# A change to a kernel

A Trainium2 kernel in raw Bass. Each change is traced through the code before it is run; then its result is given, and at the end why.

## The inputs

From the reference program:

~~~python
D_MODEL = 1024
BATCH = 1
SEQ = 128
DEPTH = 1
DEC_BATCH = 1
DEC_SEQ = 256
PAST_LEN = 128
GRID_W = 64
FOURIER_WIDTH = D_MODEL
N_FOURIER_GROUPS = 8
FOURIER_GROUP_DIM = FOURIER_WIDTH // N_FOURIER_GROUPS
N_RET_HEADS = D_MODEL // 256
RET_HEAD_DIM = 128
RET_WIDTH = N_RET_HEADS * RET_HEAD_DIM
CHUNK = 128
IN_WIDTH = FOURIER_WIDTH + 4 * RET_WIDTH + 2 * D_MODEL
N_EXPERTS = 64
N_EXPERT_GROUPS = 8
TOPK_GROUPS = 4
TOP_K = 8
EXPERT_DIM = 256
SHARED_DIM = 256
ROUTED_SCALE = 2.5
ROPE_BASE = 10000.0
EPS = 1e-6
kernel_name = 'hybrid_fnet_retention_moe_diffusion_step'
_drawn_inputs = setup_inputs
def setup_inputs(seed: int = 0) -> dict:
    key = jax.random.key(seed)
    ks = jax.random.split(key, 32)
    f32 = jnp.float32
    n = lambda i, shape, s: jax.random.normal(ks[i], shape, f32) * s
    gam = 1.0 - 2.0 ** (-5.0 - jnp.arange(N_RET_HEADS, dtype=f32))
    decay0 = jnp.log(gam) - jnp.log1p(-gam)
    st_shape = (DEC_BATCH, DEPTH, N_RET_HEADS, RET_HEAD_DIM, RET_HEAD_DIM)
    return {
        'x_prompt': n(0, (BATCH, SEQ, D_MODEL), 1.0),
        'x_sample': n(1, (DEC_BATCH, DEC_SEQ, D_MODEL), 1.0),
        'state_ret_fwd': n(2, st_shape, 0.5),
        'state_ret_bwd': n(3, st_shape, 0.5),
        'c': n(4, (DEC_BATCH, D_MODEL), 1.0),
        'c_ctx': n(5, (D_MODEL,), 1.0),
        'w_ada': n(6, (DEPTH, D_MODEL, 6 * D_MODEL), 0.5 * D_MODEL ** -0.5),
        'b_ada': n(7, (DEPTH, 6 * D_MODEL), 0.02),
        'norm1_g': 1.0 + n(8, (DEPTH, D_MODEL), 0.01),
        'norm2_g': 1.0 + n(9, (DEPTH, D_MODEL), 0.01),
        'w_in': n(10, (DEPTH, D_MODEL, IN_WIDTH), D_MODEL ** -0.5),
        'ret_decay_fwd': decay0[None] + n(11, (DEPTH, N_RET_HEADS), 0.01),
        'ret_decay_bwd': decay0[None] + n(12, (DEPTH, N_RET_HEADS), 0.01),
        'ret_gn_g': 1.0 + n(13, (DEPTH, RET_WIDTH), 0.01),
        'w_four_out': n(14, (DEPTH, FOURIER_WIDTH, D_MODEL), FOURIER_WIDTH ** -0.5),
        'w_ret_out': n(15, (DEPTH, RET_WIDTH, D_MODEL), RET_WIDTH ** -0.5),
        'w_out': n(16, (DEPTH, D_MODEL, D_MODEL), D_MODEL ** -0.5),
        'w_router': n(17, (DEPTH, D_MODEL, N_EXPERTS), D_MODEL ** -0.5),
        'router_bias': n(18, (DEPTH, N_EXPERTS), 0.01),
        'w_exp_gate': n(19, (DEPTH, N_EXPERTS, D_MODEL, EXPERT_DIM), D_MODEL ** -0.5),
        'w_exp_up': n(20, (DEPTH, N_EXPERTS, D_MODEL, EXPERT_DIM), D_MODEL ** -0.5),
        'w_exp_down': n(21, (DEPTH, N_EXPERTS, EXPERT_DIM, D_MODEL), EXPERT_DIM ** -0.5),
        'w_shared_gate': n(22, (DEPTH, D_MODEL, SHARED_DIM), D_MODEL ** -0.5),
        'w_shared_up': n(23, (DEPTH, D_MODEL, SHARED_DIM), D_MODEL ** -0.5),
        'w_shared_down': n(24, (DEPTH, SHARED_DIM, D_MODEL), SHARED_DIM ** -0.5),
        'final_norm_g': 1.0 + n(25, (D_MODEL,), 0.01),
    }
def setup_inputs(seed=0):
    import zlib
    import numpy as np
    out = dict(_drawn_inputs(seed))
    spreads = {}
    factors = {'state_ret_fwd': 5.785,
     'state_ret_bwd': 4.86,
     'norm1_g': 5.297,
     'norm2_g': 3.075,
     'ret_gn_g': 6.639,
     'final_norm_g': 5.604}
    for name, (base, spread) in spreads.items():
        noise = np.random.default_rng([zlib.crc32(name.encode()), seed]).standard_normal(out[name].shape)
        drawn = base * np.exp(spread * noise) if base else spread * noise
        out[name] = __import__('jax').numpy.asarray(drawn.astype(out[name].dtype))
    for name, factor in factors.items():
        out[name] = (out[name] * factor).astype(out[name].dtype)
    return out
~~~

## The kernel

This version passes the check below. Parts that the changes do not touch are left out, as marked.

~~~python
import numpy as np
import concourse.bass as bass
from concourse import mybir
from concourse.alu_op_type import AluOpType as ALU
from contextlib import ExitStack
F32 = mybir.dt.float32
BF16 = mybir.dt.bfloat16
F32R = mybir.dt.float32r
I32 = mybir.dt.int32
ACT = mybir.ActivationFunctionType
AX = mybir.AxisListType
P = 128
D = 1024
KC = D // P
CTX, LAT = 128, 256
T = CTX + LAT
TT = T // P
HC, HL = CTX // 2 + 1, LAT // 2 + 1
HALF = HL + HC
HG = P // 2
CHUNK = 256
H = 4
RW = H * P
G = 8
E = 64
EG = 8
TOPG = 4
ED = 256
SLOTS = 64
PAIRS = E // 2
FSLOTS = 32
# ... lines 32 to 38 stand in the diff
LAST_TILES = ((0, 0), (1, 0), (2, 0), (0, 1), (1, 1), (2, 1))
LAST_BANKS = (4, 5, 6, 7, 0, 1)
FURTHER = 44
EPS = 1e-6
ROUTED_SCALE = 2.5
GRID_W = 64
ROPE_BASE = 10000.0
BIG = 3.0e38
CELL = 2048
PIECE = 2 * CELL
NPIECE_SLOTS = 6
NSLOT = 4
EXPERT = 3 * CELL
NOVER = (T - FSLOTS) // FSLOTS
KEEP = 4
ROW = D + E
BANKS = 8
def constants():
    a = np.arange
    parts = {}
    parts["ident"] = np.eye(P)
    c = 2 * np.pi * ((a(P)[:, None] * a(P)[None]) % P) / P
    n = (CTX * P) ** -0.5
    parts["dft_ctx"] = np.concatenate([np.cos(c) * n, np.sin(c) * n], 1).reshape(P, 2, P)[:, :, 0:HC].reshape(P, 2 * HC)
    w = 2 * np.pi * ((a(LAT)[:, None] * a(HL)[None]) % LAT) / LAT
    n = (LAT * P) ** -0.5
    both = np.stack([np.cos(w) * n, np.sin(w) * n], 1).reshape(2, P, 2 * HL)
    parts["dft_lat"] = np.concatenate([both[0], both[1]], 1)
    two = np.eye(2)
    turned = np.concatenate([a(0, HG, 2), a(1, HG, 2)])
    parts["chan_even"] = np.kron(two, np.cos(c[0:HG, turned]))
    parts["chan_odd"] = np.kron(two, np.sin(c[0:HG, turned]))
    row = a(P)
    mid_group = np.where(row % 32 < 4, row % 4 + row // 64 * 4, -1)
    mid = (mid_group[:, None] == a(G)[None]).astype(float)
    parts["mid_in"] = np.stack([mid, -mid], 2).reshape(P, 2 * G)
    parts["mid_sum"] = np.concatenate([mid, np.zeros((P, 32 - G))], 1)
    parts["mid_out"] = np.where(a(38)[None] == 6 + row[:, None] // HG, (-1.0) ** row[:, None], 0.0)
    nf = P // 4
    inv = np.float32(ROPE_BASE) ** (-a(nf, dtype=np.float32) / np.float32(nf))
    t = a(LAT)
    ar = (t // GRID_W).astype(np.float32)[:, None] * inv[None]
    ac = (t % GRID_W).astype(np.float32)[:, None] * inv[None]
    ang = np.concatenate([ar, ar, ac, ac], 1).astype(np.float64)
    sign = np.where((a(P) // nf) % 2 == 0, -1.0, 1.0)
    cos, sin = np.cos(ang), np.sin(ang) * sign
    parts["rope_cos"] = np.concatenate([cos[:P], cos[P:]], 1)
    parts["rope_sin"] = np.concatenate([sin[:P], sin[P:]], 1)
    parts["ident_pair"] = np.tile(np.eye(E), (P // E, 1))
    parts["before"] = (a(P)[:, None] < a(P)[None]).astype(float)
# ... lines 89 to 99 left out
    key[list(AHEAD)] = -1e5 * (1 + a(len(AHEAD)))
    parts["key"] = np.tile(key[None], (P, 1))
    far = a(UNEVEN)
    sorted_n = E - len(AHEAD)
# ... lines 104 to 114 left out
        out.append(v.astype(np.float32))
    return np.concatenate(out, 1), at
def distances():
    delta = np.arange(3 * P)[None] - P - np.arange(P)[:, None]
    return np.concatenate([np.maximum(delta, 0), np.maximum(-delta, 0)], 1).astype(np.float32)
CONST_AT = constants()[1]
NCONST = max(b for _, b in CONST_AT.values())
NFIRST = CONST_AT["dft_ctx"][1]
PLACES = (("ada2", 0), ("win0", 2), ("ada3", 3), ("win1", 1), ("ada0", 4), ("ada1", 5), ("win2", 0), ("win3", 3), ("win5", 4),
          ("win6", 5), ("win4", 2), ("four0", 1), ("four1", 0), ("ada4", 3), ("ada5", 2), ("win7", 4), ("ada8", 3), ("win8", 2),
          ("ada9", 5), ("ret", 4), ("ada6", 0), ("ada7", 1), ("win9", 5), ("ada10", 3), ("ada11", 2), ("out0", 0), ("out1", 1))
PIECES = [name for name, _ in PLACES]
PLACE = dict(PLACES)
HELD = {name: [n for n in PIECES[:i] if PLACE[n] == PLACE[name]] for i, name in enumerate(PIECES)}
def psum_tiles():
    out = []
    def pos(lo, hi):
        return [(f"pos{k}", "M" if k % 2 else "N") for k in range(lo, hi)]
    def h1(lo, hi):
        return [(f"h1T{k}", "A" if k % 2 else "V") for k in range(lo, hi)]
    out.extend([("cols1", "V")] + pos(0, 4) + [("sc10", "V")] + pos(4, 5) + [("sc1t0", "V")] + pos(5, 8) + [("sc11", "V"), ("sc1t1", "V")])
    out.extend([("uo0", "A"), ("uo1", "V"), ("ue0", "A"), ("ue1", "V"), ("uo2", "A"), ("uo3", "V"), ("sh10", "V"), ("sh11", "V"),
                ("ue2", "A"), ("sh1t0", "V"), ("ue3", "V"), ("sh1t1", "V")])
    out.extend(h1(0, 4) + [("ush", "V"), ("um", "A"), ("ushT", "V")] + h1(4, 8))
    out.extend([("ch0", "V"), ("ch1", "A"), ("ch2", "V"), ("ch3", "A"), ("chm", "V")])
    for n, eng in (("q", "V"), ("k", "V"), ("v", "A"), ("sw", "A")):
        out.extend((f"{n}{t}", eng) for t in range(TT))
    for t in range(TT):
        out.extend([(f"qT{t}", "A"), (f"kT{t}", "V")])
    out.extend([("g1s", "V"), ("state0", "A"), ("state1", "A"), ("sc_ctx", "V")])
    out.extend((f"sc_lat{h}", "V") for h in range(H))
    out.append(("o0", "V"))
    for t in (1, 2):
        out.extend([(f"o{t}", "V"), (f"cross_f{t}", "V"), (f"cross_b{t}", "V")])
    for m in range(KC):
        out.extend([(f"gf{m}", "A"), (f"fo{m}", "V")])
        if m == 5:
            out.extend((f"retT{t}", "V") for t in range(TT))
    for m in range(KC):
        out.append((f"gr{m}", "A"))
        if m == 5:
            out.append(("sh2s", "V"))
        out.append((f"ro{m}", "V"))
        if m == 1:
            out.append(("sc2s", "V"))
    def turned(t):
        return [(f"h2T{t}0", "A"), (f"h2T{t}1", "V")]
    out.extend([("mix00", "V"), ("mix01", "V"), ("mix10", "V"), ("g2s", "V"), ("mix11", "V")])
    out.extend(turned(0) + [("mix20", "V")] + turned(1) + [("mix21", "V"), ("back00", "A"), ("back01", "V"), ("logitsT0", "A"), ("logitsT1", "A")])
    out.extend([("back10", "B"), ("logits0", "A"), ("back11", "B"), ("logits1", "A")] + turned(2))
# ... lines 165 to 171 stand in the diff
BANK, BEFORE, IN_BANK = {}, {}, {}
_b = BANKS - 1
for _name, _, *_at in PLACED:
    _b = _at[0] if _at else (_b + 1) % BANKS
    BANK[_name], BEFORE[_name] = _b, IN_BANK.get(_b)
    IN_BANK[_b] = _name
TILE_AT = {name: n for n, (name, _) in enumerate(TILES)}
TURN = {}
for _n, (_name, _eng) in enumerate(TILES):
    TURN[_name] = sum(e == _eng for _, e in TILES[:_n + 1])
LAST_READ = {f"ada{i}": f"{name}{i % 2}" for name, i0 in (("sh1", 0), ("sc1", 2)) for i in (i0, i0 + 1)}
LAST_READ |= {f"ada{i}": f"{name}s" for name, i0 in (("g1", 4), ("sh2", 6), ("sc2", 8), ("g2", 10)) for i in (i0, i0 + 1)}
LAST_READ |= {"win0": "ush", "win1": "ush", "win2": "q2", "win3": "k2", "win4": "v2", "win5": "sw2", "win6": "gf3",
              "four0": "fo7", "win7": "gf7", "four1": "fo7", "win8": "gr3", "win9": "gr7", "ret": "ro7",
              "out0": "mix20", "out1": "mix21"}
def trunk_kernel(nc, A, outs, consts, dists):
    y_prompt, y_sample, new_f, new_b = outs
    ctx = ExitStack()
    with ctx:
        home = {}
        def sb(name, shape, dt=F32):
            home[name] = -(-nc.sbuf_base // 32) * 32
            return ctx.enter_context(nc.sbuf_tensor(name, shape, dt))
        def within(name, of, at, n):
            return nc.alloc_sbuf_tensor_at(name, [P, n], F32R, offset=home[of] + 4 * at)[:, :]
        ring = sb("ring", [P, NSLOT * EXPERT])
        C = sb("consts_sb", [P, NCONST])
        x = sb("x", [P, TT, D])
        hT = sb("hT", [P, KC, T])
        U = sb("U", [P, 3072])
        Fm = sb("Fm", [P, KC * 2 * HALF])
        VG = sb("VG", [P, 3072])
        QK = sb("QK", [P, 3072])
        DT = sb("DT", [P, H, 3 * P])
        MB = sb("MB", [P, 1024])
        S0 = sb("S0", [P, 2, H, P])
        AB = sb("AB", [P, 2, 768])
        work = sb("work", [P, 1024])
        small = sb("small", [P, 320])
        cond = sb("cond", [P, 2, KC])
        condr = sb("condr", [P, KC, 32])
        cbf = sb("cbf", [P, 2, P], BF16)
        idx = sb("idx", [P, KEEP + 1], I32)
        idx_f = sb("idx_f", [P, KEEP + 1])
        cw = sb("cw", [P, KEEP])
        fsel = sb("fsel", [P, 2])
        fsel_bf = sb("fsel_bf", [P, 2], BF16)
        item_bf = sb("item_bf", [P, 2], BF16)
        perm = sb("perm", [E, E])
        perm_bf = sb("perm_bf", [E, E], BF16)
# ... lines 222 to 239 left out
        mergedT = U[:, :].rearrange("p (g t) -> p g t", g=G)
# ... lines 241 to 245 left out
        four_mid = Fm[0:G, 1792:1792 + D]
# ... lines 247 to 309 left out
        sg_w = Fm[:, 0:2048].rearrange("p (k f) -> p k f", k=KC)
# ... lines 311 to 318 left out
        sg = VG[:, 0:256]
# ... lines 320 to 336 left out
        ahead_bf = sb("ahead_bf", [E, len(AHEAD)], BF16)
# ... lines 338 to 340 left out
        rank_f = MB[:, 768:768 + T // 2].bitcast(BF16)
# ... lines 342 to 391 left out
        def emptied(eng, name):
            eng.wait_ge(sem(f"emptied_{TILES[TILE_AT[name]][1]}"), TURN[name])
# ... lines 394 to 400 left out
        def column(table, b):
            return table[:, b:b + 1] if isinstance(b, int) else table[:, bass.ds(b, 1)]
# ... lines 403 to 408 left out
        def load_gate_up(sp, row, e, landed):
            w = ring[:, e * EXPERT:(e + 1) * EXPERT]
            src = (lambda a: a[row:row + P, :]) if isinstance(row, int) else (lambda a: a[bass.ds(row, P), :])
            sp.dma_start(w[:, 0:CELL], src(w_eg)).then_inc(sem(landed), 16)
            sp.dma_start(w[:, CELL:2 * CELL], src(w_eu)).then_inc(sem(landed), 16)
        def load_down(sp, row, e, landed):
            w = ring[:, e * EXPERT:(e + 1) * EXPERT]
            src = w_ed[row:row + P, :] if isinstance(row, int) else w_ed[bass.ds(row, P), :]
# ... lines 417 to 420 left out
        def _(sp):
# ... lines 422 to 427 left out
            for name in PIECES:
# ... lines 429 to 444 left out
                elif name == "four0":
                    dst = piece(name).rearrange("p (j n) -> p j n", j=4)
                    for n in range(4):
                        rows = w_four[n % 2:HG:2, n // 2:G:2, :]
# ... lines 449 to 458 left out
            sp.dma_start(sg_w, w_sg).then_inc(sem("shared_in"), 16)
# ... lines 460 to 471 left out
            def ahead(n, part, src, landed):
                row = AHEAD[n] * P
# ... lines 474 to 490 left out
            for p in range(2, PAIRS):
# ... lines 492 to 496 left out
                if p == 2:
                    computed(sp, "shT2")
# ... lines 499 to 529 left out
        def _(pool):
# ... lines 531 to 552 left out
            def store_row(name):
                emptied(pool, f"{name}s")
# ... lines 555 to 572 left out
            emptied(pool, "state1")
            pool.dma_start(new_f[0, 0].rearrange("h d e -> d h e"), state_sb[:, 0, :, :]).then_inc(sem("states_written"), 16)
            pool.dma_start(new_b[0, 0].rearrange("h d e -> d h e"), state_sb[:, 1, :, :]).then_inc(sem("states_written"), 16)
            emptied(pool, "sc_lat3")
# ... lines 577 to 588 left out
            for t in range(TT):
                emptied(pool, f"back{t}0")
                emptied(pool, f"back{t}1")
# ... lines 592 to 596 left out
            for p in range(2):
                pool.wait_ge(sem("slots_ready"), p + 1)
                if p == 1:
                    computed(pool, "su2")
# ... lines 601 to 620 left out
        def _(pe):
            mm = nc.tensor.matmul
            turn = [0]
            def bank(name):
                n = TILE_AT[name]
                assert n == turn[0], (name, TILES[turn[0]])
                turn[0] += 1
                if BEFORE[name]:
                    emptied(pe, BEFORE[name])
                return ps[BANK[name]]
# ... lines 631 to 644 left out
            def row_turned_in(o, name, j):
                emptied(pe, f"{name}{j}")
# ... lines 647 to 749 left out
            emptied(pe, "ush")
# ... lines 751 to 758 left out
            for j in range(4):
                emptied(pe, f"uo{j}")
                emptied(pe, f"ue{j}")
                if j == 0:
                    emptied(pe, "um")
# ... lines 764 to 774 left out
            emptied(pe, "h1T6")
            emptied(pe, "h1T7")
# ... lines 777 to 780 left out
            for t in range(TT):
                for name, nat in (("q", q_nat), ("k", k_nat)):
                    if t:
                        pe.wait_ge(sem(f"{name}_rotated"), t)
                    else:
                        emptied(pe, f"{name}0")
# ... lines 787 to 798 left out
            emptied(pe, "v2")
# ... lines 800 to 805 left out
            emptied(pe, "qT2")
            emptied(pe, "kT2")
# ... lines 808 to 816 left out
            emptied(pe, "sc_ctx")
# ... lines 818 to 822 left out
            for t in (1, 2):
                o = bank(f"o{t}")
                for h in range(H):
                    emptied(pe, f"sc_lat{h}")
# ... lines 827 to 835 left out
            def fourier(m):
# ... lines 837 to 841 left out
                done(mm(o[:, 0:HALF], four_mid[:, m * P:(m + 1) * P], mixed_mid[0:G, :], start=False, stop=True))
            for m in range(KC):
# ... lines 844 to 847 left out
                if m == 0:
                    emptied(pe, "ch3")
                    emptied(pe, "chm")
# ... lines 851 to 860 left out
            for m in range(KC):
# ... lines 862 to 865 left out
                if m == 0:
                    piece_landed(pe, "ret")
                    emptied(pe, "retT2")
# ... lines 869 to 893 left out
            def turned_back(t, parts=(0, 1)):
                emptied(pe, f"h2T{t}0")
                emptied(pe, f"h2T{t}1")
# ... lines 897 to 904 left out
            def logits_T_in(o, t):
                emptied(pe, f"h2T{t}0")
                emptied(pe, f"h2T{t}1")
# ... lines 908 to 913 left out
            def logits_in(o, t):
                emptied(pe, f"logitsT{t}")
                done(mm(o[:, 0:E], logitsT[:, t * P:(t + 1) * P], const("ident_pair"), start=True, stop=True))
            def shared_hidden(tile, w, t):
                pe.wait_ge(sem("shared_in"), 48)
                shared_part(bank(f"{tile}{t}"), w, t, 0, KC)
            def shared_part(o, w, t, lo, hi):
                for k in range(lo, hi):
                    ins = mm(o[:, 0:ED], hT[:, k, t * P:(t + 1) * P], w[:, k, :], start=(k == 0), stop=(k == KC - 1))
                if hi == KC:
                    done(ins)
            def shared_T(t):
                emptied(pe, f"su{t}")
# ... lines 927 to 948 left out
            shared_part(sg0, sg_w, 0, 0, 4)
            logits_T_in(logitsT2, 2)
            shared_part(sg0, sg_w, 0, 4, 6)
            logits_in(logits2, 2)
            shared_part(sg0, sg_w, 0, 6, KC)
            turned_back(2)
            shared_hidden("su", su_w, 0)
# ... lines 956 to 964 left out
            shared_part(sg1, sg_w, 1, 0, 2)
# ... lines 966 to 974 left out
            for t in range(TT):
                ins = mm(o[0:E, E:2 * E], cbf[:, 1, 0:E], sel_bf[:, t, :], start=(t == 0), stop=(t == TT - 1))
            done(ins)
            shared_part(sg1, sg_w, 1, 2, 4)
            pe.wait_ge(sem("rank_ready"), 1)
            for t in range(TT):
                ins = nc.tensor.transpose(rankT_in[0:E, t * P:(t + 1) * P], r_rank[:, t, :], ident)
            done(ins)
            shared_part(sg1, sg_w, 1, 4, 6)
            pe.wait_ge(sem("ahead_ready"), 1)
            pe.wait_ge(sem("rankT_ready"), 1)
            slots_ahead(0)
            slots_ahead(1)
            shared_part(sg1, sg_w, 1, 6, KC)
            shared_hidden("su", su_w, 1)
            shared_hidden("su", su_w, 2)
            o = bank("order")
            pe.wait_ge(sem("perm_ready"), 1)
            mm(o[0:1, 0:E], cols[0:E, 8:9], perm[:, :], start=True, stop=True)
            even = PAIRS - UNEVEN
            for q in range(4):
                out, number = o[q * 32:(q + 1) * 32, E:E + PAIRS], cols[0:E, 8:9].broadcast_to([E, 32])
                mm(out[:, 0:even], number, perm[:, q // 2:2 * even:2], start=True, stop=True)
                ins = mm(out[:, even:PAIRS], number, perm[:, 2 * even + q // 3:E:2], start=True, stop=True)
            done(ins)
            pe.wait_ge(sem("perm_ready"), 2)
            o = bank("start")
            pe.wait_ge(sem("further_ready"), 1)
            done(mm(o[0:E, 0:1], cbf[0:E, 0, 0:E], further_bf[0:E, :], start=True, stop=True))
            def late_items():
                pe.wait_ge(sem("mine_ready"), 4)
                o = bank("items")
                mm(o[0:1, 0:P], cols[0:E, 8:9], mine, start=True, stop=True)
                mm(o[0:1, P:2 * P], cols[0:E, 11:12], mine, start=True, stop=True)
                mm(o[0:1, 2 * P:2 * P + 1], cols[0:E, 11:12], further_n, start=True, stop=True)
                done(mm(o[:, 3 * P:3 * P + 1], ahead, cols[0:E, 11:12], start=True, stop=True))
            def late_ranks():
                o = bank("rank_f")
                mm(o[:, 0:T], mine, rankT, start=True, stop=True)
                done(mm(o[:, T:T + E], mine, ident[0:E, 0:E], start=True, stop=True))
            def tokens(n, lo, hi):
                for k in range(4):
                    ins = nc.tensor.transpose(lo[:, k * P:(k + 1) * P], xg[n][:, k * P:(k + 1) * P], ident)
                first = ins
                for k in range(4, KC):
                    ins = nc.tensor.transpose(hi[:, (k - 4) * P:(k - 3) * P], xg[n][:, k * P:(k + 1) * P], ident)
                return first, ins
            lo = bank("tokens0a")
            hi = bank("tokens0b")
# ... lines 1024 to 1029 stand in the diff
            gathered = 16 * (LAST // 2 + 1)
            landed = LAST // 2 + 1
            def tokens_of(p):
                pe.wait_ge(sem(f"gathered{p % 2}"), 16 * (p // 2 + 1))
                if p > 2:
                    pe.wait_ge(sem("summed"), 6 * (p - 2))
                if p == 1:
                    last_in(4)
                    last_in(5)
                for ins in tokens(p % 2, ps[4], ps[5]):
                    ins.then_inc(sem("tokens_done"), 1)
            def slots_of(p):
                if p > 2:
                    pe.wait_ge(sem("slot_found"), p)
                if p > 3:
                    pe.wait_ge(sem("summed"), 6 * (p - 3))
                if p == 2:
                    last_in(6)
                if p < PAIRS - UNEVEN:
                    ins = spread_rows(ps[6], perm_bf, 2 * p, 2, rankT_bf)
                else:
                    for q in range(4):
                        at = 2 * p + q // 3
                        ins = mm(ps[6][q * 32:(q + 1) * 32, 0:T], perm_bf[:, at:at + 1].broadcast_to([E, 32]), rankT_bf, start=True, stop=True)
                ins.then_inc(sem("slots_done"), 1)
            def parts_of(p):
                if p < PAIRS - UNEVEN:
                    return [(n, slice(n * SLOTS, (n + 1) * SLOTS)) for n in range(2)]
                return [(q // 3, slice(q * FSLOTS, (q + 1) * FSLOTS)) for q in range(4)]
            def gate_up(p):
                s = half_of(p)
                if p:
                    pe.wait_ge(sem("xT_ready"), 2 * p)
                    pe.wait_ge(sem("hid_ready"), p)
                else:
                    last_in(0)
                pe.wait_ge(sem(f"gate_up_slot{s}"), 64 * (p // 2 + 1))
                for k in range(KC):
                    for n, rows in parts_of(p):
                        ins = mm(ps[0][rows, :], xT[:, k, rows], expert(2 * s + n)[0][:, k, :, :], start=(k == 0), stop=(k == KC - 1))
                ins.then_inc(sem("gate_up_done"), 1)
# ... lines 1071 to 1079 stand in the diff
                ins.then_inc(sem("hidT_done"), 1)
            def down(p):
                s = half_of(p)
                pe.wait_ge(sem("hidT_ready"), p + 1)
                pe.wait_ge(sem(f"down_slot{s}"), 32 * (p // 2 + 1))
                if p:
                    pe.wait_ge(sem("lo_ready"), 2 * p)
                else:
                    last_in(2)
                    last_in(3)
                for h in range(2):
                    for j in range(2):
                        for n, rows in parts_of(p):
                            ins = mm(ps[2 + h][rows, :], hidT[:, j, rows], expert(2 * s + n)[1][:, j, h * 512:(h + 1) * 512],
                                     start=(j == 0), stop=(j == 1))
                    ins.then_inc(sem("down_done"), 1)
            def scatter_tile(p, g, banks):
                t, h = g // 2, g % 2
                o, k = ps[banks[g]][:, :], p % KEEP
                shared = p < 2 * 6 and g == p // 2
                if shared:
                    j = p % 2
                    if p == 0:
                        emptied(pe, "shT2")
                    if p == 1:
                        pe.wait_ge(sem("shared_in"), 64)
                    mm(o, shT_sb[:, t, j, :], sd_w[j][:, h * 512:(h + 1) * 512], start=True, stop=False)
                for n, y in enumerate((y_hi, y_lo)):
                    ins = mm(o, slotT[k][:, t * P:(t + 1) * P], y[:, h * 512:(h + 1) * 512], start=(n == 0 and not shared), stop=(n == 1))
                ins.then_inc(sem("scattered"), 1)
            def tokens_next(q):
                pe.wait_ge(sem(f"gathered{NEXT}"), q * 16 + (gathered + 16))
                pe.wait_ge(sem("summed"), q * 6 + 6 * (LAST + 1))
                stand_alone(pe, "pe_passed")
                for ins in tokens(NEXT, ps[4], ps[5]):
                    ins.then_inc(sem("tokens_done"), 1)
            def slots_of_duo(p):
                j = p - PAIRS
                pe.wait_ge(sem("summed"), 6 * (p - 3))
                if j:
                    pe.wait_ge(sem("expert_ready"), j)
                else:
                    pe.wait_ge(sem("slot_found"), p)
                spread_rows(ps[6], item_bf, 2 * j, 2, rank_f)
                spread_rows(ps[7], ident, 2 * j, 2, expert_f).then_inc(sem("slots_done"), 1)
            def slots_next(q):
                pe.wait_ge(sem("picked_ready"), q * 2 + 2)
                pe.wait_ge(sem("expert_ready"), q + 1)
                stand_alone(pe, "pe_passed")
                spread_rows(ps[6], fsel_bf, 0, 2, rank_f)
                spread_rows(ps[7], fsel, 0, 2, expert_f).then_inc(sem("slots_done"), 1)
            def gate_up_duo(s):
                for k in range(KC):
                    for c in range(4):
                        ins = mm(ps[0][c * FSLOTS:(c + 1) * FSLOTS, 0:ED], xT[:, k, c * FSLOTS:(c + 1) * FSLOTS],
                                 expert(2 * s + c // 2)[0][:, k, c % 2, :], start=(k == 0), stop=(k == KC - 1))
                ins.then_inc(sem("gate_up_done"), 1)
            def down_duo(s):
                for j in range(2):
                    for c in range(4):
                        ins = mm(ps[2][c * FSLOTS:(c + 1) * FSLOTS, :], hidT[:, j, c // 2 * SLOTS:c // 2 * SLOTS + FSLOTS],
                                 expert(2 * s + c // 2)[1][:, j, c % 2 * 512:(c % 2 + 1) * 512], start=(j == 0), stop=(j == 1))
                ins.then_inc(sem("down_done"), 2)
            def scatter_duo_tile(halves, g):
                t, h = g // 2, g % 2
                for n, y in enumerate((y_hi, y_lo)):
                    ins = mm(ps[4 + g % 4][:, :], halves[h][:, t * P:(t + 1) * P], y[:, 0:512], start=(n == 0), stop=(n == 1))
                ins.then_inc(sem("scattered"), 1)
            def scatter(p, tiles):
                if 0 in tiles:
                    pe.wait_ge(sem("lo_ready"), 2 * (p + 1))
                    if p:
                        pe.wait_ge(sem("summed"), 6 * p)
                    else:
                        last_in(7)
                early = p < PAIRS - 3
                if not early and 0 in tiles and p + 2 <= LAST:
                    pe.wait_ge(sem("xT_ready"), 2 * (p + 2))
                for g in tiles:
                    if early and g in (1, 2):
                        pe.wait_ge(sem("xT_ready"), 2 * (p + 2) + g - 2)
                    if early and g == 3:
                        pe.wait_ge(sem("slot_found"), p + 4)
                    if not early and g == 2 and PAIRS <= p + 3 <= LAST:
                        pe.wait_ge(sem("expert_ready"), p + 4 - PAIRS)
                    if g >= 4:
                        pe.wait_ge(sem("summed"), 6 * p + g - 3)
                    scatter_tile(p, g, FREE_FIRST if early else IN_ORDER)
            def scatter_two(p):
                first = p == LAST - 2
                if first:
                    pe.wait_ge(sem("summed"), 6 * p)
                    pe.wait_ge(sem("xT_ready"), 2 * (p + 2))
                for n, (t, h) in enumerate(LAST_TILES):
                    if n == 0 or not first and n == 3:
                        pe.wait_ge(sem("lo_ready"), 2 * p + (2 if first or n else 1))
                    if first and LAST_BANKS[n] == 1:
                        pe.wait_ge(sem("hidT_ready"), LAST)
                    o = ps[LAST_BANKS[n]][:, :]
                    for i, y in enumerate((y_hi, y_lo)):
                        ins = mm(o, slotT[p % KEEP][:, t * P:(t + 1) * P], y[:, h * 512:(h + 1) * 512], start=(first and i == 0), stop=(not first and i == 1))
# ... lines 1181 to 1195 stand in the diff
                if p + 2 < PAIRS:
                    slots_of(p + 2)
                elif p + 2 == LAST:
                    slots_of_duo(p + 2)
                hidden_T(p)
                scatter(p - 1, range(4))
                down(p)
                scatter(p - 1, range(4, 6))
            gate_up(LAST - 1)
            tokens_of(LAST)
            hidden_T(LAST - 1)
            scatter_two(LAST - 2)
            down(LAST - 1)
            scatter_two(LAST - 1)
            def further(q):
                p = q + LAST
                pe.wait_ge(sem(f"gate_up_slot{NEXT_HALF}"), q * 64 + 64 * landed)
                pe.wait_ge(sem("xT_ready"), p * 2)
                pe.wait_ge(sem("hid_ready"), p)
                stand_alone(pe, "pe_passed")
                gate_up_duo(NEXT_HALF)
                slots_next(q)
                hidden_T(p)
                pe.wait_ge(sem("hidT_ready"), p + 1)
                pe.wait_ge(sem("lo_ready"), p * 2)
                pe.wait_ge(sem(f"down_slot{NEXT_HALF}"), q * 32 + 32 * landed)
                stand_alone(pe, "pe_passed")
                down_duo(NEXT_HALF)
                pe.wait_ge(sem("lo_ready"), p * 2 + 2)
                pe.wait_ge(sem("summed"), p * 6)
                stand_alone(pe, "pe_passed")
                for g in range(6):
                    if g == 2:
                        pe.wait_ge(sem("expert_ready"), q + 2)
                    if g >= 4:
                        pe.wait_ge(sem("summed"), p * 6 + (g - 3))
                    scatter_duo_tile((slotT[0], slotT_half), g)
                tokens_next(q)
            pe.wait_ge(sem("summed"), 6 * LAST)
            further_rounds(pe, further)
        @block.scalar
        def _(act):
            chain = [0]
            turns = [0]
            def link(ins):
                chain[0] += 1
                ins.then_inc(sem("act_chain"), 1)
                act.wait_ge(sem("act_chain"), chain[0])
            def tile(name):
                act.wait_ge(sem("tile_done"), TILE_AT[name] + 1)
# ... lines 1246 to 1323 left out
            for kind in ("gf", "gr"):
                for m in range(KC):
                    n = m + (KC if kind == "gr" else 0)
                    if n >= 2:
                        emptied(act, f"{'fo' if n - 2 < KC else 'ro'}{(n - 2) % KC}")
                    o = tile(f"{kind}{m}")
                    emptied_by(nc.scalar.activation(tmpg[:, m % 2, :], o[:, 0:T], ACT.Sigmoid), f"{kind}{m}")
                    if kind == "gf":
                        if m:
                            emptied(act, f"fo{m - 1}")
# ... lines 1334 to 1369 left out
            def shared_silu(t):
                o = tile(f"sg{t}")
                if t:
                    emptied(act, f"su{t - 1}")
# ... lines 1374 to 1379 left out
            squares(1)
            turned_2(0)
            turned_2(1)
            turned_back(0, 0)
            act.wait_ge(sem("x1_ready"), 3)
            squares(2)
            logits_T(1)
            nc.scalar.activation(s_silu[:, 0:1], ssq[:, 2:3], ACT.Sigmoid).then_inc(sem("act_passed"), 1)
            scores(0)
            scores(1)
            turned_2(2)
            turned_back(1, 0)
            turned_back(1, 1)
            logits_T(2)
            scores(2)
            act.wait_ge(sem("act_passed"), 3)
            shared_silu(0)
            turned_back(2, 0)
            turned_back(2, 1)
            o = tile("rankT")
            nc.scalar.copy(rankT_bf, o[0:E, 0:T]).then_inc(sem("rankT_ready"), 1)
            emptied_by(nc.scalar.copy(rankT, o[0:E, 0:T]), "rankT")
            shared_silu(1)
            halves = [xT[:, 0:4, :], xT[:, 4:8, :]]
            for n, name in enumerate(("tokens0a", "tokens0b")):
                o = tile(name)
                emptied_by(nc.scalar.copy(halves[n], o[:, :].rearrange("p (k s) -> p k s", k=4)), name)
            def silu(p):
                act.wait_ge(sem("gate_up_done"), p + 1)
                if not (isinstance(p, int) and p == 0):
                    act.wait_ge(sem("hid_ready"), p)
                nc.scalar.activation(sg, ps[0][:, 0:ED], ACT.Silu).then_inc(sem("silu_ready"), 1)
            def turned(p):
                for n in range(2):
                    act.wait_ge(sem("tokens_done"), p * 2 + (n - 1))
                    nc.scalar.copy(halves[n], ps[4 + n][:, :].rearrange("p (k s) -> p k s", k=4)).then_inc(sem("xT_ready"), 1)
            def hidden_T(p):
                act.wait_ge(sem("hidT_done"), p + 1)
                if not (isinstance(p, int) and p == 0):
                    act.wait_ge(sem("down_done"), p * 2)
                nc.scalar.copy(hidT, ps[1][:, 0:2 * P].rearrange("p (j s) -> p j s", j=2)).then_inc(sem("hidT_ready"), 1)
            def outputs(p):
                for h in range(2):
                    act.wait_ge(sem("down_done"), p * 2 + (h + 1))
                    if h == 0 and not (isinstance(p, int) and p == 0):
                        act.wait_ge(sem("scattered"), p * 6)
                    nc.scalar.copy(y_hi[:, h * 512:(h + 1) * 512], ps[2 + h][:, :]).then_inc(sem("hi_ready"), 1)
            def outputs_duo(p):
                act.wait_ge(sem("down_done"), p * 2 + 2)
                act.wait_ge(sem("scattered"), p * 6)
# ... lines 1430 to 1445 stand in the diff
                hidden_T(p)
                outputs_duo(p)
                turned(p + 1)
            further_rounds(act, further)
            nc.scalar.activation(ssq[:, 0:1], rstd[:, 0:1], ACT.Sqrt).then_inc(sem("act_passed"), 1)
            act.wait_ge(sem("act_passed"), 4)
            def squares_3(t):
                act.wait_ge(sem("x_low"), t + 1)
                act.wait_ge(sem("x2_ready"), t + 1)
                nc.scalar.activation(hTf[:, t * D:(t + 1) * D], x[:, t, :], ACT.Square, accum_out=ssq[:, t:t + 1]).then_inc(sem("ssq3"), 1)
            def root_3(t):
                act.wait_ge(sem("var3"), t + 1)
                nc.scalar.activation(rstd[:, t:t + 1], rstd[:, t:t + 1], ACT.Sqrt).then_inc(sem("std3"), 1)
            squares_3(0)
            squares_3(1)
            root_3(0)
            squares_3(2)
            root_3(1)
            root_3(2)
        @block.vector
        def _(dve):
            v = nc.vector
            chain = [0]
            turns = [0]
            def link(ins):
                chain[0] += 1
                ins.then_inc(sem("vec_chain"), 1)
                dve.wait_ge(sem("vec_chain"), chain[0])
            def tile(name):
                dve.wait_ge(sem("tile_done"), TILE_AT[name] + 1)
                return ps[BANK[name]]
            def emptied_by(ins, name):
                assert TURN[name] == turns[0] + 1, name
                turns[0] += 1
                ins.then_inc(sem("emptied_V"), 1)
            def weighed(name, j, c):
                i, parts, _, _ = SECTION[name]
                w = piece(f"ada{i + j}").rearrange("p (k n) -> p k n", k=KC)
                part = parts[2 * c + j]
                piece_landed(dve, f"ada{i + j}")
                link(v.tensor_scalar(part, w[:, 0, :], condr[:, 0, c:c + 1], None, ALU.mult))
                for k in range(1, KC):
                    ins = v.scalar_tensor_tensor(part, w[:, k, :], condr[:, k, c:c + 1], part, ALU.mult, ALU.add)
                    if k < KC - 1:
                        link(ins)
                ins.then_inc(sem(f"{name}_weighed"), 1)
            def row_of(name):
                o = tile(f"{name}s")
                if name == "sc2":
                    dve.wait_ge(sem("states_written"), 32)
# ... lines 1496 to 1611 left out
            for n in (0, 2):
                emptied(dve, f"ue{n}")
# ... lines 1614 to 1651 left out
            v.tensor_copy(cbf[:, 0, :], const("before")).then_inc(sem("cbf_ready"), 1)
            v.memset(cbf[:, 1, :], 1.0).then_inc(sem("cbf_ready"), 1)
            for n, e in enumerate(AHEAD):
# ... lines 1655 to 1683 left out
            for n in range(4 * D // CHUNK):
                j, at = divmod(n * CHUNK, D)
                up, down = four_even(j, at, CHUNK), four_back(j, at, CHUNK)
                link(v.tensor_tensor(four_odd(j, at, CHUNK), up, down, ALU.subtract))
                ins = v.scalar_tensor_tensor(up, down, cols[:, 16:17], up, ALU.mult, ALU.add)
# ... lines 1689 to 1707 left out
            for t in range(TT):
# ... lines 1709 to 1729 left out
                if t == 0:
                    emptied(dve, "sw2")
# ... lines 1732 to 1880 left out
            def shared_hidden(t):
                o = tile(f"su{t}")
                emptied(dve, f"sg{t}")
                v.tensor_tensor(s_hid[t], s_silu, o[:, 0:ED], ALU.mult).then_inc(sem("emptied_S"), 1)
# ... lines 1885 to 1911 left out
            shared_hidden(0)
# ... lines 1913 to 1928 left out
            shared_hidden(1)
# ... lines 1930 to 1943 left out
            def late_items():
                o = tile("items")
                link(v.tensor_copy(tab[0:1, 0:2 * P], o[0:1, 0:2 * P]))
                link(v.tensor_copy(total, o[0:1, 2 * P:2 * P + 1]))
                emptied_by(v.tensor_copy(shift, o[:, 3 * P:3 * P + 1]), "items")
                dve.wait_ge(sem("emptied_V"), turns[0])
                firsts = C[0:1, CONST_AT["item"][0]:CONST_AT["item"][0] + 2 * FURTHER:2]
                link(v.tensor_scalar(round_at, firsts, total, None, ALU.is_lt))
                link(v.tensor_reduce(rg[0:1, 856:857], round_at, AX.X, ALU.add))
                v.tensor_copy(tab_rounds, rg[0:1, 856:857]).then_inc(sem("table_ready"), 1)
                link(v.tensor_copy(item_bf[:, :], ident[:, 0:2]))
                o = tile("rank_f")
                link(v.tensor_scalar(rank_f, o[:, 0:T], shift, None, ALU.subtract))
                emptied_by(v.tensor_copy(expert_f, o[:, T:T + E]), "rank_f")
                dve.wait_ge(sem("emptied_V"), turns[0])
# ... lines 1959 to 1962 left out
            def hidden(p, k):
                dve.wait_ge(sem("silu_ready"), p + 1)
                if not (isinstance(p, int) and p == 0):
                    dve.wait_ge(sem("hidT_done"), p)
                v.scalar_tensor_tensor(turned_order(hid), by_parity(sg), cw[:, k:k + 1], by_parity(ps[0][:, ED:2 * ED]), ALU.mult, ALU.mult).then_inc(sem("hid_ready"), 1)
            def sums(p, banks=IN_ORDER):
                for g in range(6):
# ... lines 1970 to 1972 left out
                    if isinstance(p, int) and p == 0:
# ... lines 1974 to 1999 left out
            def hidden_duo(p):
                dve.wait_ge(sem("silu_ready"), p + 1)
                dve.wait_ge(sem("hidT_done"), p)
                for n in range(2):
                    a = slice(n * SLOTS, n * SLOTS + FSLOTS)
                    b = slice(n * SLOTS + FSLOTS, (n + 1) * SLOTS)
                    ins = v.scalar_tensor_tensor(turned_order(hid[a, :]), by_parity(sg[a, :]), cw[a, 0:1], by_parity(ps[0][b, 0:ED]), ALU.mult, ALU.mult)
# ... lines 2007 to 2018 left out
            for p in range(PAIRS):
# ... lines 2020 to 2029 left out
                if p == 0:
                    shared_hidden(2)
                    late_items()
# ... lines 2033 to 2130 left out
~~~

## The check

Each version is built for the chip and then run in the instruction-level simulator with its race detector on. The run must end, and the outputs must be finite and agree with the reference within bounds. A version can fail by a data race, a semaphore race, a deadlock, NaN or inf, wrong values, a read of memory that it has not written, or a refusal by the build. The simulator fills memory that was never written with NaN and refuses most reads of bytes that still belong to an earlier tile.

## Change 1, to the kernel above

~~~diff
--- before.py
+++ after.py
@@ -32,7 +32,7 @@
 LAST = PAIRS
 NEXT = LAST % 2
 NEXT_HALF = (LAST + 1) % 2
-AHEAD = (4, 5, 6, 7)
+AHEAD = (13, 27, 43, 61)
 UNEVEN = 5
 FREE_FIRST = (7, 4, 5, 6, 7, 4)
 IN_ORDER = (4, 5, 6, 7, 4, 5)
@@ -165,7 +165,7 @@
     out.extend([("logitsT2", "A"), ("logits2", "A"), ("sg0", "G", 7), ("back20", "B", 6), ("back21", "B", 0), ("su0", "S", 1)])
     out.extend([("rank", "V", 2), ("count", "V", 3), ("rankT", "A", 4), ("slots0", "V", 5), ("slots1", "V", 6), ("sg1", "G", 0)])
     out.extend([("su1", "S", 7), ("su2", "S", 1), ("order", "V", 2), ("start", "V", 3), ("tokens0a", "A", 4), ("tokens0b", "A", 5)])
-    out.extend([("sg2", "G", 7), ("shT0", "A", 2), ("shT1", "A", 3), ("items", "V", 2), ("shT2", "A", 3), ("rank_f", "V", 7)])
+    out.extend([("sg2", "G", 7), ("items", "V", 2), ("shT0", "A", 2), ("shT1", "A", 3), ("rank_f", "V", 7), ("shT2", "A", 1)])
     return out
 PLACED = psum_tiles()
 TILES = [(name, eng) for name, eng, *_ in PLACED]
@@ -1024,6 +1024,8 @@
             pe.wait_ge(sem("gathered0"), 16)
             for ins in tokens(0, lo, hi):
                 done(ins)
+            sg2 = bank("sg2")
+            shared_part(sg2, sg_w, 2, 0, 2)
             def last_in(b):
                 emptied(pe, IN_BANK[b])
             emptied(pe, "tokens0b")
@@ -1071,9 +1073,11 @@
             def hidden_T(p):
                 pe.wait_ge(sem("hid_ready"), p + 1)
                 if isinstance(p, int) and p == 0:
-                    last_in(1)
+                    emptied(pe, "su2")
                 else:
                     pe.wait_ge(sem("hidT_ready"), p)
+                if isinstance(p, int) and p == 1:
+                    last_in(1)
                 stand_alone(pe, "pe_passed")
                 for j in range(2):
                     ins = nc.tensor.transpose(ps[1][:, j * P:(j + 1) * P], hid[:, j * P:(j + 1) * P], ident)
@@ -1181,15 +1185,16 @@
                     ins.then_inc(sem("scattered"), 1)
             slots_of(2)
             gate_up(0)
-            shared_hidden("sg", sg_w, 2)
+            shared_part(sg2, sg_w, 2, 2, 4)
             tokens_of(1)
+            shared_part(sg2, sg_w, 2, 4, KC)
+            late_items()
+            hidden_T(0)
             shared_T(0)
             shared_T(1)
-            hidden_T(0)
-            late_items()
+            down(0)
+            late_ranks()
             shared_T(2)
-            late_ranks()
-            down(0)
             for p in range(1, PAIRS - 1):
                 gate_up(p)
                 tokens_of(p + 1)
@@ -1430,16 +1435,16 @@
                 nc.scalar.copy(y_hi[:, 0:512], ps[2][:, :]).then_inc(sem("hi_ready"), 2)
             for p in range(LAST):
                 silu(p)
+                turned(p + 1)
                 if p == 0:
                     shared_silu(2)
-                turned(p + 1)
+                hidden_T(p)
                 if p == 0:
                     shared_T(0)
                     shared_T(1)
-                hidden_T(p)
+                outputs(p)
                 if p == 0:
                     shared_T(2)
-                outputs(p)
             def further(q):
                 p = q + LAST
                 silu(p)
~~~

### Trace

1. The diff, in order.
- `AHEAD` goes from (4, 5, 6, 7) to (13, 27, 43, 61), still four entries. It feeds `key`, `row = AHEAD[n] * P` and `for n, e in enumerate(AHEAD)`.
- The tile list becomes sg2(7), items(2), shT0(2), shT1(3), rank_f(7), shT2(1); shT2 leaves bank 3 for bank 1.
- PE takes `bank("sg2")` after tokens0 and runs k 0..1 there.
- `hidden_T`: p=0 waits on su2, p=1 gains `last_in(1)`.
- The PE prologue is reordered. ACT's p=0 order becomes silu, turned(1), shared_silu(2), hidden_T, shared_T(0), shared_T(1), outputs, shared_T(2).

2. Does `assert n == turn[0]` hold? PE takes tokens0a, tokens0b, sg2, items (late_items), shT0, shT1, rank_f (late_ranks), shT2. That equals the list. The three groups of sg2 cover k 0..1, 2..3 and 4..7. Only the last reaches `if hi == KC: done(ins)`, and no other tile is finished meanwhile, so `tile_done` keeps its numbering.

3. Is the open sg2 group disturbed? Between its parts PE writes ps[6] (slots_of(2)), ps[0] (gate_up(0)) and ps[4], ps[5] (tokens_of(1)). Bank 7 is untouched. The Trainium skill's PSUM page confines a start's clearing to its own bank and quadrants, so the sum survives. BEFORE[sg2] is su1, emptied by DVE's `shared_hidden(1)`. The removed `shared_in` 48 wait was already met for su0 on PE.

4. Are sg2's operands overwritten now that its tail follows tokens_of(1)? The xg[1] gather waits only for `computed(pool, "su2")`, which never covered sg2 before either. xT was already filled by tokens0 before the old sg2. `hid` could be written once gate_up(0) finished, also before the old sg2 was guarded. None of these is a new exposure.

5. Bank 1 now holds su2, the ps[1] transposes of hidden_T(0), shT2, then those of hidden_T(1). hidden_T(0) waits `emptied(pe, "su2")`. BEFORE[shT2] is also su2, which says nothing of the intervening raw use. Can shT2 overwrite what ACT is copying into hidT? `down(0)` precedes it on PE with `wait_ge(sem("hidT_ready"), p + 1)`, that is 1, an increment of that very copy. hidden_T(1) waits hidT_ready 1 and `last_in(1)`, now shT2. The reuse and the bank collision are both closed.

6. Other banks. Bank 2: order, items, shT0, then down(0) behind `last_in(2)` = shT0. Bank 3: start, shT1, then `last_in(3)` = shT1. Bank 7: sg2, rank_f, then scatter(0) behind `last_in(7)` = rank_f. gate_up(0) waits for sg1 in bank 0. All closed.

7. Deadlock? DVE blocks inside late_items on rank_f, now issued after down(0). down(0) needs hidT_ready 1, shT0 and shT1 emptied, and down_slot1 at 32. hidT needs hid_ready 1. The old PE issued hidden_T(0) before late_items, so DVE's hidden(0) must precede its items wait, or the passing version would hang. shT0 waits for items, emptied before DVE's rank_f wait. shared_T(0) and shared_T(1) need su0 and su1, both earlier. ACT's shared_silu(2) needs sg2 and su1; hidden_T(0) needs su2, emptied by shared_hidden(2) before late_items. mine_ready 4 is raised in unprinted lines; nothing printed ties it to hidT_done.

8. ACT after that: outputs(0) takes down_done 1 and 2, issued before rank_f; shared_T(2) follows. PE's shT2 needs su2 only. A-tile order is tokens0a, tokens0b, shT0, shT1, shT2, matching ACT. V order is items, rank_f, matching DVE. SP's `computed(sp, "shT2")` at p=2 waits for a tile finished before the pair loop. No cycle shows.

9. SBUF lifetimes: hidT is now written before PE transposes s_hid[0] and s_hid[1], and outputs(0) writes y_hi while shared_T(2) may read s_hid[2]. If those views overlap, this is a race. Their placements are left out. SP guards its p=2 load on shT2, so s_hid more likely lies under something SP loads. Open, without evidence of overlap. shT_sb is read by scatter(0) only behind `emptied(pe, "shT2")`.

10. AHEAD: the largest row is 61 * 128 = 7808, plus 128 is 7936, within 64 * 128 = 8192. Keys remain -1e5 to -4e5 by position, and tables are sized by len(AHEAD). The printed users index by list or by e; whether lines 1655 onwards assume adjacent experts is not printed. Tokens above the fixed slots go to the further items whatever the expert.

11. No fault is established. The riskiest new access is shT2 into bank 1 after hidden_T(0), closed by down(0)'s `hidT_ready` wait and by `last_in(1)` at p=1. The residual doubt is the unseen placement of y_hi and hidT against s_hid. The forecast is a pass.

Verdict before the run: it passes the check (chance of passing: 77 in 100).

### Result

The version passed the check.

## Why change 1 passed

A near version deadlocked:

~~~text
DeadlockException: Deadlock detected!
simulate(): machine quiescent with 14 timeline(s) still parked — deadlock:
  Core 0: DVE waits for ACT, ACT waits for PE, PE waits for DVE.
  The program has branches, so an instruction said to be still to come may never run.
  Core 0: DVE is stuck at I-7432 (TensorTensor, kernel.py:1888): emptied_G (Sem104) is 2 and must be >= 3. ACT I-5826 (Activation, kernel.py:1379) would add 1, but comes 2 instructions after I-5823, where ACT is stuck.
  Core 0: ACT is stuck at I-5823 (TensorCopy, kernel.py:1425): hidT_done (Sem199) is 0 a
~~~

From that version to this one:

~~~diff
--- before.py
+++ after.py
@@ -166,5 +166,5 @@
     out.extend([("rank", "V", 2), ("count", "V", 3), ("rankT", "A", 4), ("slots0", "V", 5), ("slots1", "V", 6), ("sg1", "G", 0)])
     out.extend([("su1", "S", 7), ("su2", "S", 1), ("order", "V", 2), ("start", "V", 3), ("tokens0a", "A", 4), ("tokens0b", "A", 5)])
-    out.extend([("sg2", "G", 7), ("shT0", "A", 2), ("shT1", "A", 3), ("items", "V", 2), ("rank_f", "V", 7), ("shT2", "A", 1)])
+    out.extend([("sg2", "G", 7), ("items", "V", 2), ("shT0", "A", 2), ("shT1", "A", 3), ("rank_f", "V", 7), ("shT2", "A", 1)])
     return out
 PLACED = psum_tiles()
@@ -1186,11 +1186,11 @@
             slots_of(2)
             gate_up(0)
+            shared_part(sg2, sg_w, 2, 2, 4)
             tokens_of(1)
-            shared_part(sg2, sg_w, 2, 2, 5)
+            shared_part(sg2, sg_w, 2, 4, KC)
+            late_items()
             hidden_T(0)
-            shared_part(sg2, sg_w, 2, 5, KC)
             shared_T(0)
             shared_T(1)
-            late_items()
             down(0)
             late_ranks()
@@ -1437,7 +1437,8 @@
                 silu(p)
                 turned(p + 1)
+                if p == 0:
+                    shared_silu(2)
                 hidden_T(p)
                 if p == 0:
-                    shared_silu(2)
                     shared_T(0)
                     shared_T(1)
~~~

The riskiest point is bank 1: su2, then the `hidden_T(0)` transposes, then shT2. PE's `emptied(pe, "su2")` makes `hidden_T(0)` wait for DVE's `shared_hidden(2)`, which waits `emptied(dve, f"sg{t}")` with t=2, and so for ACT's `shared_silu(2)`.

Two orders keep that chain open. PE issues `shared_part(sg2, sg_w, 2, 4, KC)`, which reaches `done(ins)`, before `hidden_T(0)`. ACT runs `shared_silu(2)` before `hidden_T(p)`.

The near version broke both. The message shows DVE at emptied_G 2, needing 3; ACT I-5826 would raise it, but ACT is stuck at I-5823 with `hidT_done` 0, and ACT waits for PE, which waits for DVE. PE's exact wait is cut off; it is likely the su2 wait. Moving ACT alone would still hang by the code, since PE would hold k 5 to 7 of sg2 behind `hidden_T(0)` (not run).

The later reuse of bank 1 by shT2 is kept by `down(0)`, whose `hidT_ready` wait of 1 follows ACT's copy out of `ps[1]`, and by `last_in(1)` at p=1. The deciding rule, a wait whose only increment sits behind itself in a cycle of in-order queues, comes from the code and the message.

On a chip. No chip run of this version is shown, and a pass in the simulator leaves that open.

The trace in hindsight. The forecast was right. Steps 5, 7 and 8 decided it; step 7 names the chain of sg2, su2 and `shared_hidden(2)`, though it never says that ACT's order and the early end of sg2 break the cycle.

Step 4, "waits only for `computed(pool, "su2")`", is false: `pool.wait_ge(sem("slots_ready"), p + 1)`, 2 for p=1, stands there too.

Step 9, "hidT is now written before PE transposes s_hid[0] and s_hid[1]", is false: PE waits for `hidT_ready` only in `down(0)`, after both, so nothing printed orders them.

The pass settles, for the simulator, the doubts of step 9 on overlap, step 10 on adjacent experts and step 7 on `mine_ready`, all of which rested on left-out lines.

To carry over. When a raw use of a PSUM bank is put behind another tile's `emptied` wait, follow that wait through each engine's in-order queue, and check that every matmul and drain it needs is issued before the instruction that waits.
